# A change to a kernel

A Trainium2 kernel in Tile. Each change is traced through the code before it is run; then its result is given, and at the end why.

## The inputs

From the reference program:

~~~python
D_MODEL = 1024
BATCH = 1
SEQ = 256
DEPTH = 2
CHUNK = 64
EPS = 1e-6
POOL_WINDOWS = (2, 4, 8, 16)
POOL_GROUP = D_MODEL // 4
POOL_WIDTH = 4 * POOL_GROUP
SGU_LEN = 128
SGU_HEAD_DIM = 128
SGU_WIDTH = D_MODEL
SGU_HEADS = SGU_WIDTH // SGU_HEAD_DIM
GLA_HEADS = 4
GLA_KW = D_MODEL // 2
GLA_VW = D_MODEL
GLA_DK = GLA_KW // GLA_HEADS
GLA_DV = GLA_VW // GLA_HEADS
GLA_RANK = 16
GLA_TAU = 16.0
SB_HEAD_DIM = 128
SB_WIDTH = D_MODEL
SB_HEADS = SB_WIDTH // SB_HEAD_DIM
SB_QBLOCK = 128
EVEN_SIZES = (POOL_WIDTH, SGU_WIDTH, SGU_WIDTH, POOL_WIDTH + SGU_WIDTH)
ODD_SIZES = (GLA_KW, GLA_KW, GLA_VW, GLA_RANK, SB_WIDTH, SB_WIDTH, SB_WIDTH, GLA_VW + SB_WIDTH)
EVEN_IN = sum(EVEN_SIZES)
ODD_IN = sum(ODD_SIZES)
EVEN_MIX = POOL_WIDTH + SGU_WIDTH
ODD_MIX = GLA_VW + SB_WIDTH
N_EVEN = (DEPTH + 1) // 2
N_ODD = DEPTH // 2
DEPTH_2 = 1
MIX_WIDTH = D_MODEL
D_CONV = MIX_WIDTH // 2
D_SSM = MIX_WIDTH - D_CONV
CONV_HEAD_DIM = 64
CONV_HEADS = D_CONV // CONV_HEAD_DIM
def setup_inputs(seed=0):
    out = dict(first_inputs(seed))
    for name, value in second_inputs(seed + 1).items():
        if name != "x":
            out[name + "_2"] = value
    return out
def setup_inputs(seed=0):
    import zlib
    import numpy as np
    out = dict(_drawn_inputs(seed))
    spreads = {}
    factors = {'pool_scale': 4.191,
     'sgu_norm_g': 8.0,
     'sgu_b': 3.499,
     'gla_gate_b': 8.0,
     'gla_norm_g': 8.0,
     'ffn1_norm_2': 7.069,
     'lambda_re_2': 64.0,
     'lambda_im_2': 22.832,
     'log_dt_2': 26.8,
     'ssm_b_re_2': 32.608,
     'ssm_b_im_2': 33.008,
     'ssm_c_re_2': 34.808,
     'ssm_c_im_2': 32.248,
     'glu_b_2': 28.426,
     'out_norm_conv_2': 27.477,
     'out_norm_ssm_2': 24.925,
     'ffn2_norm_2': 8.0}
    for name, (base, spread) in spreads.items():
        noise = np.random.default_rng([zlib.crc32(name.encode()), seed]).standard_normal(out[name].shape)
        drawn = base * np.exp(spread * noise) if base else spread * noise
        out[name] = __import__('jax').numpy.asarray(drawn.astype(out[name].dtype))
    for name, factor in factors.items():
        out[name] = (out[name] * factor).astype(out[name].dtype)
    return out
~~~

## The kernel

This version passes the check below. Parts that the changes do not touch are left out, as marked.

~~~python
import math
from collections import deque
from contextlib import ExitStack
from itertools import chain
import numpy as np
import concourse.bass as bass
import concourse.tile as tile
from concourse import mybir
from concourse._compat import with_exitstack
F32 = mybir.dt.float32
F32R = mybir.dt.float32r
U32 = mybir.dt.uint32
# ... lines 13 to 16 left out
D = 1024
T = 256
# ... lines 19 to 24 left out
for _n, _w in (
    ("c", 8), ("cond", 8),
    ("ada0_sc", 8), ("ada0_sh", 8), ("g0", 8),
# ... lines 28 to 34 left out
    ("sg", 1), ("nsg", 1), ("one", 1), ("mhalf", 2),
# ... lines 36 to 50 left out
def host_arrays(i):
# ... lines 52 to 54 left out
    a["x"] = i["x"].reshape(2, 128, D)
    w = i["even_in_w"][0]
    a["we"] = _units_in(np.concatenate([w[:, 2048:3072], w[:, 0:2048], w[:, 3072:]], 1))
# ... lines 58 to 60 left out
    s = w[:, 2064:5136].reshape(D, 3, 2, 512)
# ... lines 62 to 66 left out
    for n in ("1", "2"):
        wg = i[f"ffn{n}_w_gate_2"][0].reshape(D, NFF, 1, 256)
        wu = i[f"ffn{n}_w_up_2"][0].reshape(D, NFF, 1, 256)
        a[f"wf{n}"] = _units_in(np.concatenate([wg, wu], 2).reshape(D, 2 * DFF))
# ... lines 71 to 75 left out
    ada = i["ada_w"].reshape(2, D, 3, D)
    wm = i["w_mod_2"][0].reshape(D, 9, D)
# ... lines 78 to 80 left out
    ab = i["ada_b"].reshape(2, 3, D)
    bm = i["b_mod_2"][0].reshape(9, D)
    two = lambda v: np.concatenate([v.T, v.T], 0)
    val = {
        "c": _col(i["c"][0]), "cond": _col(i["cond_2"][0]),
        "ada0_sc": _col(ab[0, 1]), "ada0_sh": _col(ab[0, 0]), "g0": _col(i["norm_g"][0]),
# ... lines 87 to 100 left out
        "one": np.ones((128, 1), f), "mhalf": np.full((128, 2), -0.5, f),
    }
    a["cols"] = np.ascontiguousarray(np.concatenate([val[n].astype(f, copy=False) for n in COLS], 1))
    a["rows"] = np.stack([
        i["sgu_b"][0].reshape(D), i["final_g"], i["final_norm_2"]])
# ... lines 106 to 113 left out
    cst = [np.eye(128), np.ones((128, 128)), r[:, None] > r[None, :], sw, r[:, None] < r[None, :],
           (r[:, None] <= r[None, :]) & (r[:, None] // 64 == r[None, :] // 64),
           np.tile(np.arange(T) % 64 != 0, (128, 1))]
    a["cst"] = np.ascontiguousarray(np.concatenate([np.asarray(m, f) for m in cst], 1))
    t = np.arange(T)
    pt = np.zeros((4, T, T), f)
    for g, wd in enumerate(WINDOWS):
# ... lines 121 to 128 left out
def build(ctx, tc, I, out, dbg=None):
# ... lines 130 to 145 left out
    V, A, P, PE = nc.vector, nc.scalar, nc.gpsimd, nc.tensor
    ctx.enter_context(tc.manual_schedule())
    big = lambda shape, name: bigp.tile(shape, F32, tag="big", name=name)
    t2 = lambda shape, name: tp.tile(shape, F32, tag="t2", name=name)
    aux = lambda shape, name: paux.tile(shape, F32, tag="aux", name=name)
    bank = lambda shape, name: pacc.tile(shape, F32, tag="acc", name=name)
# ... lines 152 to 154 left out
    nc.sync.dma_start(cols, I["cols"])
    col = lambda n, j=None, w=1: (
        cols[:, COLS[n][0]:COLS[n][0] + COLS[n][1]] if j is None else cols[:, COLS[n][0] + j:COLS[n][0] + j + w])
    x = [xp.tile([128, D], F32, name=f"x{t}") for t in range(2)]
    cst = cp.tile([128, 6 * 128 + T], F32, name="cst")
    ident, ones, tri, swap, strict, glam = (cst[:, 128 * j:128 * j + 128] for j in range(6))
    cstart = cst[:, 768:768 + T]
# ... lines 162 to 164 left out
    c1, c2 = sil[:, 0:8], sil[:, 8:16]
    def row(n):
        r = bcp.tile([128, D], F32, tag="bc", name=f"row_{n}", bufs=1)
        j = ROWS.index(n)
        nc.sync.dma_start(r, I["rows"][j:j + 1, :].to_broadcast([128, D]))
# ... lines 170 to 189 left out
    after = clock.after
# ... lines 191 to 195 left out
    def silu(dst, src):
        A.activation(dst, src, AF.Silu)
        table[0] = None
    def split(dst_hi, dst_lo, src):
        A.activation(dst_hi, src, AF.Copy)
        V.tensor_tensor(dst_lo, src, dst_hi.bitcast(F32), ALU.subtract)
    class Stream:
# ... lines 203 to 206 left out
        def add(self, kind, src, use=None):
            self.items.append((kind, src, use))
        def load(self):
            while self.loaded < len(self.items) and len(self.raws) + self.held < self.RAW:
                src = self.items[self.loaded][1]
                raw = rawp.tile([128, 2048], F32, tag="raw", name="raw")
                if callable(src):
                    src(raw)
                else:
                    nc.sync.dma_start(raw, src)
                self.raws.append(raw)
                self.loaded += 1
        def one(self, defer=None):
            self.load()
            kind, _, use = self.items[self.at]
            self.at += 1
            raw = self.raws.popleft()
            if kind == "w":
                hi = hp.tile([128, 2048], F32R, tag="hi", name="hi")
                lo = hp.tile([128, 2048], F32R, tag="lo", name="lo")
                A.activation(hi, raw, AF.Copy)
                rest = lambda: V.tensor_tensor(lo, raw, hi.bitcast(F32), ALU.subtract)
                if defer is None:
                    rest()
                else:
                    defer.append(rest)
                    self.held += 1
                self.ready.append((hi, lo))
                self.live += 1
            elif kind == "f":
                self.ready.append(raw)
                self.held += 1
            else:
                use(raw)
            self.load()
        def tick(self, n, mods=True, defer=None):
            while n and self.at < len(self.items):
# ... lines 244 to 246 left out
                kind = self.items[self.at][0]
                if kind == "w" and self.live >= self.LIVE or kind == "f" and self.held >= self.RAW or (
                        kind == "m" and not mods):
                    return
                n -= kind != "f"
                self.one(defer)
        def take(self, n):
            while len(self.ready) < n:
                self.one()
            return [self.ready.popleft() for _ in range(n)]
# ... lines 257 to 261 left out
    S = Stream()
    def block(release=0, units=1, mods=True):
        S.done(release)
        clock.run()
        if mods:
            next(side[0], None)
        S.tick(units, mods)
        clock.n += 1
    side = [iter(())]
    mods, ssm = {}, {}
# ... lines 272 to 274 left out
            pending.popleft()()
    def mod(kind, b, cv, bias, name, g=None, half=False):
        st = {}
        def use(u):
            def run(raw):
                if u == 0:
                    settle(1)
                    st["acc"] = accp.tile([128, D], F32, tag="acc", name="macc")
                acc = st["acc"]
                for jj in range(2):
                    j = 2 * u + jj
                    src = raw[:, jj * D:(jj + 1) * D]
                    if j == 0:
                        A.activation(acc, src, AF.Copy, scale=cv[:, 0:1])
                    else:
                        V.scalar_tensor_tensor(acc, src, cv[:, j:j + 1], acc, ALU.mult, ALU.add)
                if u == 3:
                    pending.append(final)
                    after(4, lambda: settle(0 if pending and pending[0] is final else 1))
            return run
        def final():
            acc = st["acc"]
            if kind == "gate":
                G = bcp.tile([128, D], F32, tag="gate", name=f"G_{name}")
                for h in range(2):
                    c = slice(h * 512, h * 512 + 512)
                    ps = aux([128, 512], "pgate")
                    PE.matmul(ps, lhsT=ones, rhs=acc[:, c], start=True, stop=False)
                    for k in range(4):
                        PE.matmul(ps[:, k * 128:k * 128 + 128], lhsT=col(bias, 4 * h + k).to_broadcast([128, 128]),
                                  rhs=ident, start=False, stop=k == 3)
                    A.activation(G[:, c], ps, AF.Copy, scale=0.5 if half else 1.0)
                mods["G_" + name] = G
                return
            ps = aux([128, 8], "pcol")
            for k in range(8):
                PE.matmul(ps[:, k:k + 1], lhsT=acc[:, k * 128:(k + 1) * 128], rhs=ones[:, 0:1], start=True, stop=True)
            v = cp.tile([128, 8], F32, name=f"{kind}_{name}")
            mods[f"{kind}_{name}"] = v
            V.tensor_tensor(v, ps, col(bias), ALU.add)
            if kind == "S":
                V.scalar_tensor_tensor(v, v, 1.0, col(g), ALU.add, ALU.mult)
        return [("m", I["mod"][b, u], use(u)) for u in range(4)]
    def weave(ws, ms=(), *spans):
        at, k = [[] for _ in ws], 0
        for lo, hi, n in spans:
            for j in range(n):
                at[lo + (hi - lo) * j // n].append(ms[k])
                k += 1
        assert k == len(ms)
        for w, others in zip(ws, at):
            for it in others:
                S.add(*it)
            S.add(*w)
    def load_ssm(raw, n, h):
        nc.sync.dma_start(raw, ssm[n][h])
    W = lambda arr, us: [("w", arr[u], None) for u in us]
    chunk_units = lambda arr, cs: W(arr, [2 * c + h for c in cs for h in range(2)])
    first = {}
    def first_mod(kind, b, n):
# ... lines 335 to 367 stand in the diff
        ins, outs = ([chunk_units(w, [c + j]) for j in order] for w, c in ((win, c0), (wout, 0)))
        return ins[0] + ins[1] + outs[0] + ins[2] + outs[1] + ins[3] + outs[2] + outs[3]
    def ffn_order(wi, wd):
        o = chunk_units(wi, [0, 1])
        for c in range(2, NFF):
            o += chunk_units(wi, [c]) + W(wd, [c - 2])
        return o + W(wd, [NFF - 2, NFF - 1])
    weave([("f", I["poolw"][0], None)] + chunk_units(I["we"], range(EARLY, 6)) + gate_order(I["we"], 6, I["weo"], EG),
          mod("S", 3, c1, "ada1_sc", "o", g="g1") + mod("H", 4, c1, "ada1_sh", "o")
          + mod("gate", 2, c1, "ada0_g", "e") + mod("S", 6, c2, "m_sc1", "f1", g="n_f1"), (0, 16, 12), (16, 23, 4))
    weave(chunk_units(I["wo"], range(10)) + gate_order(I["wo"], 10, I["woo"], OG),
          mod("H", 7, c2, "m_sh1", "f1")
          + mod("gate", 5, c1, "ada1_g", "o") + mod("gate", 8, c2, "m_g1", "f1", half=True)
          + mod("S", 9, c2, "m_sc2", "m", g="n_mix") + mod("H", 10, c2, "m_sh2", "m"), (6, 30, 20))
    weave(ffn_order(I["wf1"], I["wd1"]), mod("gate", 11, c2, "m_g2", "m")
          + mod("S", 12, c2, "m_sc3", "f2", g="n_f2") + mod("H", 13, c2, "m_sh3", "f2"), (6, 27, 12))
    weave(chunk_units(I["wm"], range(3)))
    for n, then in (("dW", chunk_units(I["wm"], [3])), ("dV", [])):
        for h in range(2):
            S.add("f", lambda raw, n=n, h=h: load_ssm(raw, n, h))
        weave(then)
    weave(W(I["glu"], [0]) + W(I["wmo"], range(4)))
    weave(ffn_order(I["wf2"], I["wd2"]), mod("gate", 14, c2, "m_g3", "f2", half=True), (6, 27, 4))
    wg = cp.tile([128, 8, 16], F32, name="wglr")
    wgh, wgl = (cp.tile([128, 8, 16], F32R, name=n) for n in ("wglrh", "wglrl"))
    def rstd_of(ss):
        w, parts = ss.shape[1], ss.shape[2]
        ms = sp.tile([128, w], F32, tag="ms", name="ms")
        if parts == 2:
            P.tensor_scalar(ms, ss[:, :, 0], ss[:, 0, 1:2], EPS, ALU.add, ALU.add)
        else:
            P.tensor_scalar(ms, ss[:, :, 0], EPS, None, ALU.add)
        r = sp.tile([128, w], F32, tag="rstd", name="rstd")
        P.tensor_tensor(r, ms, cols[:, COLS["mhalf"][0]:COLS["mhalf"][0] + w], ALU.pow)
        return r
    def sumsq(src, ss, n=D):
        junk = tp.tile([128, D], F32, tag="xn", name="junk", bufs=1)
        A.activation(junk[:, 0:src.shape[-1]], src, AF.Square, scale=1.0 / math.isqrt(n), accum_out=ss)
    def new_ss(w=1, parts=1):
        return sp.tile([128, w, parts], F32, tag=f"ss{w}{parts}", name="ss")
    def norm_a(t, ss):
        r = rstd_of(ss)
        xn = tp.tile([128, D], F32, tag="xn", name="xn", bufs=1)
        V.tensor_scalar(xn, x[t], r, None, ALU.mult)
        return xn
    def norm_b(xn, alloc=None):
        ps = [(alloc or aux)([128, 4, 128], "pT") for _ in range(2)]
        for k in range(8):
            PE.transpose(ps[k // 4][:, k % 4, :], xn[:, k * 128:(k + 1) * 128], ident)
        return ps
    def norm_c(t, ps, name):
        Sc, H = mods["S_" + name], mods["H_" + name]
        hs = [t2([128, 4, 128], "hT") for _ in range(2)]
        for k in range(4):
            A.activation(hs[0][:, k, :], ps[0][:, k, :], AF.Identity, scale=Sc[:, k:k + 1], bias=H[:, k:k + 1])
            V.tensor_scalar(hs[1][:, k, :], ps[1][:, k, :], Sc[:, 4 + k:5 + k], H[:, 4 + k:5 + k], ALU.mult, ALU.add)
        for hf in range(2):
            split(xh[:, hf * 4:hf * 4 + 4, tslice(t)], xl[:, hf * 4:hf * 4 + 4, tslice(t)], hs[hf])
    def mm3(ps, ah, al, bh, bl, start, stop):
        PE.matmul(ps, lhsT=ah, rhs=bh, start=start, stop=False)
        PE.matmul(ps, lhsT=ah, rhs=bl, start=False, stop=False)
        PE.matmul(ps, lhsT=al, rhs=bh, start=False, stop=stop)
    def tok(us, t, wait=False, mid=None, mods=True, steps=None):
        ps = mmt([128, 512], "ptok")
        ks = [(k, us[k // 4], slice((k % 4) * 512, (k % 4) * 512 + 512)) for k in range(8)]
        if wait:
            for k, (hi, _), c in ks:
                PE.matmul(ps, lhsT=xh[:, k, tslice(t)], rhs=hi[:, c], start=k == 0, stop=False)
                PE.matmul(ps, lhsT=xl[:, k, tslice(t)], rhs=hi[:, c], start=False, stop=False)
            for k, (_, lo), c in ks:
                PE.matmul(ps, lhsT=xh[:, k, tslice(t)], rhs=lo[:, c], start=False, stop=k == 7)
        else:
            for k, (hi, lo), c in ks:
# ... lines 441 to 444 left out
                if k == 4 and mid is None and steps is None:
                    S.done(t)
                    S.tick(1, mods)
                mm3(ps, xh[:, k, tslice(t)], xl[:, k, tslice(t)], hi[:, c], lo[:, c], k == 0, k == 7)
        return ps
    class Chan:
        def __init__(self, us, q, wait=False):
            self.ps = mmt([128, 2, T], "pchan")
            self.todo = deque()
            for j in range(2):
                three = [[], [], []]
                for k in range(8):
# ... lines 457 to 459 left out
                    for n, (a, b) in enumerate(((hi[:, c], xh), (hi[:, c], xl), (lo[:, c], xh))):
# ... lines 461 to 465 left out
                self.todo += [(j, a, b, n == 0, n == 23) for n, (j, a, b) in enumerate(order)]
        def run(self, n=16):
            for _ in range(min(3 * n, len(self.todo))):
# ... lines 469 to 476 left out
    def first_two(post, mid=None):
# ... lines 478 to 483 left out
        for j in range(2):
            post(j, 1, tok(us[j], 1, mods=j == 1 or mid is None))
# ... lines 486 to 496 left out
    class Out:
        def __init__(self):
            self.acc = [[bank([128, 512], f"acc{t}{h}") for h in range(2)] for t in range(2)]
            self.started = [False, False]
        def unit(self, t, u, yh, yl, last=False):
            hi, lo = u
            for k in range(2):
                for h in range(2):
                    c = slice(k * D + h * 512, k * D + h * 512 + 512)
                    mm3(self.acc[t][h], yh[:, k, :], yl[:, k, :], hi[:, c], lo[:, c], not self.started[t] and k == 0,
                        last and k == 1)
            self.started[t] = True
        def finish(self, t, gate):
            ss = new_ss(1, 2)
            for h in range(2):
                c = slice(h * 512, h * 512 + 512)
                tmp = t2([128, 512], "otmp")
                V.tensor_tensor(tmp, self.acc[t][h], gate[:, c], ALU.mult)
# ... lines 515 to 517 left out
    def y_split(y, yh, yl):
        ps = aux([128, 2, 128], "pyT")
# ... lines 520 to 522 left out
    class Next:
        def __init__(self, name, pre=None):
            self.name, self.pre, self.ps = name, pre, None
        def a(self, t, ss):
            if self.pre is not None:
                ss = self.pre(t, ss)
            self.xn = norm_a(t, ss)
        def b(self, t):
            norm_c(t, norm_b(self.xn), self.name)
    def tail(op, parts, gname, nxt):
        settle()
        G = mods["G_" + gname]
# ... lines 535 to 537 left out
        for t in range(2):
            for j, (u, y) in enumerate(parts):
# ... lines 540 to 553 left out
            nxt.a(t, ss)
            block(0, t, False)
    def gated(order, mix, gname, nxt, begin=None):
        ys, us = [], [None]
        def gate(n):
            q = n % 2
            if q == 0:
                us[0] = S.take(2)
            ps = chan(us[0], q)
            y = t2([128, 2, T], "y")
            silu(y, ps)
            V.tensor_tensor(y, y, mix(order[n // 2], q), ALU.mult)
            ys.append([yp.tile([128, 2, T], F32R, tag=g, name=g) for g in ("yh", "yl")])
            split(*ys[n], y)
            block(2 * q, 1 + q)
        part = lambda n, t: [v[:, :, tslice(t)] for v in ys[n]]
        for n in range(3):
            gate(n)
            if n == 1 and begin is not None:
                begin()
        op = Out()
        for n in range(3, 8):
            u = S.take(1)[0]
            for t in range(2):
                op.unit(t, u, *part(n - 3, t))
                block(t)
            gate(n)
        parts = [(S.take(1)[0], [part(n, t) for t in range(2)]) for n in range(5, 8)]
        tail(op, parts, gname, nxt)
    def show(n):
        if dbg is not None:
            for t in range(2):
                nc.sync.dma_start(dbg[n][t], x[t])
    def even(nxt):
        v, a = ([big([128, D], f"{n}{t}") for t in range(2)] for n in "va")
        def vnorm(t, r):
            V.tensor_scalar(v[t], v[t], r, None, ALU.mult)
        def post_v(j, t, ps):
            A.activation(v[t][:, j * 512:j * 512 + 512], ps, AF.Copy)
            if j == 1:
                ss = new_ss()
                sumsq(v[t], ss[:, 0])
                r = rstd_of(ss)
                after(1, lambda: vnorm(t, r))
        def post_a(j, t, ps):
            A.activation(a[t][:, j * 512:j * 512 + 512], ps, AF.Copy)
            if t == 1:
                after(1, lambda: pool1(j))
        pss = [[bank([128, 512], "ptok") if c < 2 else mmt([128, 512], "ptok") for _ in range(2)] for c in range(EARLY)]
        def half(c, n):
            hi, lo = S.take(1)[0]
            for t in range(2):
                for w in (hi, lo):
                    for k in range(4):
                        cs = slice(k * 512, k * 512 + 512)
                        for xx in ((xh, xl) if w is hi else (xh,)):
                            PE.matmul(pss[c][t], lhsT=xx[:, 4 * n + k, tslice(t)], rhs=w[:, cs],
                                      start=n == 0 and w is hi and k == 0 and xx is xh, stop=n == 1 and w is lo and k == 3)
                if n == 1:
                    post_v(c, t, pss[c][t]) if c < 2 else post_a(0, t, pss[c][t])
# ... lines 614 to 623 stand in the diff
                        channel_multiplier=-1)
        sb = row("sgu_b").rearrange("p (h s) -> p h s", s=128)
        pt = big([128, 2, 4, 128], "pt")
        nc.sync.dma_start(pt, I["pt"].rearrange("p (t g s) -> p t g s", t=2, g=4))
        pc = cp.tile([128, 4, 16], F32, name="pcorner")
        nc.sync.dma_start(pc, I["pcorner"])
        for c in range(EARLY):
            half(c, 1)
        def sgu(j, q):
            ps = aux([128, 2, T], "psgu")
            z = t2([128, 2, T], "z")
            for h in range(2):
                hh = 4 * j + 2 * q + h
                for t in range(2):
                    PE.matmul(ps[:, h, tslice(t)], lhsT=v[t][:, hh * 128:hh * 128 + 128], rhs=sw[:, hh, :], start=True,
                              stop=True)
            for h in range(2):
                hh = 4 * j + 2 * q + h
                V.scalar_tensor_tensor(z[:, h, :].rearrange("p (t s) -> p t s", t=2),
                                       ps[:, h, :].rearrange("p (t s) -> p t s", t=2), col("sgu_g", hh),
                                       sb[:, hh:hh + 1, :].to_broadcast([128, 2, 128]), ALU.mult, ALU.add)
            s_ = slice(2 * q, 2 * q + 2)
            V.tensor_tensor(u[j][:, s_, :], u[j][:, s_, :], z, ALU.mult)
        st = {}
        def pool1(gp):
            pTt = big([128, 4, T], "pT")
            for gg in range(2):
                g = 2 * gp + gg
                ps = bank([128, 2, T], "ppool")
                for ct in range(2):
                    cs = slice(g * 256 + ct * 128, g * 256 + ct * 128 + 128)
                    PE.matmul(ps[:, ct, 0:128], lhsT=a[0][:, cs], rhs=pt[:, 0, g, :], start=True, stop=True)
                    PE.matmul(ps[:, ct, 128:256], lhsT=a[1][:, cs], rhs=pt[:, 1, g, :], start=True, stop=False)
                    PE.matmul(ps[:, ct, 128:144], lhsT=a[0][:, cs], rhs=pc[:, g, :], start=False, stop=True)
                A.activation(pTt[:, gg * 2:gg * 2 + 2, :], ps, AF.Copy)
            after(1, lambda: pool2(gp, pTt))
        ya = [None, None]
        def pool2(gp, pTt):
            pw = st["pw"].rearrange("p (g k d) -> p g k d", g=4, k=2)
            ya[gp] = big([128, 4, T], "ya")
            for gg in range(2):
                ps = bank([128, 2, T], "pya")
                for dt in range(2):
                    for ct in range(2):
                        PE.matmul(ps[:, dt, :], lhsT=pw[:, 2 * gp + gg, ct, dt * 128:dt * 128 + 128],
                                  rhs=pTt[:, gg * 2 + ct, :], start=ct == 0, stop=ct == 1)
                for dt in range(2):
                    k = 2 * gg + dt
                    A.activation(ya[gp][:, k, :], ps[:, dt, :], AF.Copy, scale=col("pool_s", 4 * gp + k))
            if gp == 1:
                S.free(1)
        st["pw"] = S.take(1)[0]
        by_token(lambda t, ps: post_a(1, t, ps))
        u = [big([128, 4, T], f"u{j}") for j in range(2)]
        for j in range(2):
            def post_u(q, ps):
                A.activation(u[j][:, 2 * q:2 * q + 2, :], ps, AF.Copy)
                after(1, lambda j=j: sgu(j, q))
            by_channel(post_u)
        gated(EG, lambda c, q: (ya + u)[c][:, 2 * q:2 * q + 2, :], "e", nxt)
    def odd(nxt_in, nxt):
        gw = bcp.tile([16, 768], F32, tag="bc", name="gatew", bufs=1)
        nc.sync.dma_start(gw[:, 0:512], I["gatew"])
        glr = gw[:, 512:768]
        v = [big([128, D], f"gv{t}") for t in range(2)]
        def post_v(j, t, ps):
            A.activation(v[t][:, j * 512:j * 512 + 512], ps, AF.Copy)
        first_two(post_v, nxt_in)
        ps = aux([16, T], "pglr")
        for k in range(8):
            mm3(ps, wgh[:, k, :], wgl[:, k, :], xh[:, k, :], xl[:, k, :], k == 0, k == 7)
        A.activation(glr, ps, AF.Copy)
        sq = [[None, None], [None, None]]
        def post_cm(w, hf):
            def post(q, ps):
                if q == 0:
                    sq[hf][w] = big([128, 4, T], "sqk")
                A.activation(sq[hf][w][:, 2 * q:2 * q + 2, :], ps, AF.Copy)
# ... lines 702 to 704 left out
        def decay():
            B, l = st["B"], st["l"] = big([128, 4, T], "bcum"), big([128, 4, T], "lsig")
            for hp_ in range(2):
                ps = aux([128, 2, T], "pdec")
# ... lines 709 to 711 left out
                for h in range(2):
                    hh = 2 * hp_ + h
                    V.tensor_scalar(B[:, hh, :], ps[:, h, :], col("gate_b", hh), None, ALU.add)
            A.activation(l, B, AF.Abs)
            after(1, decay2)
        def decay2():
            B, l = st["B"], st["l"]
            log_exp()
            A.activation(l, l, AF.Exp, scale=-1.0)
            A.activation(l, l, AF.Ln, bias=1.0)
# ... lines 722 to 725 left out
        def decay3():
            B, l = st["B"], st["l"]
            eP = st["q"] = big([128, 4, T], "eP")
            A.activation(eP, B, AF.Exp, scale=1.0 / 16)
# ... lines 730 to 733 left out
        def decay4():
            B, l = st["B"], st["l"]
            A.activation(l, l, AF.Exp, scale=1.0 / 16)
            A.activation(B, B, AF.Exp, scale=-1.0 / 16)
# ... lines 738 to 749 left out
        def post_k(p, ps):
# ... lines 751 to 753 left out
            if p == 1:
                att = st["att"] = big([128, 2, 4, 128], "att")
                P.memset(att, 0.0)
                after(1, gla_att)
        def gla_att():
            q, kb, l, att = st["q"], st["kb"], st["l"], st["att"]
            ke = st["ke"] = [yp.tile([128, 4, 128], F32, tag=n, name="ke") for n in ("yh", "yl")]
            for t in range(2):
                ps = aux([128, 4, 128], "pke")
                for h in range(4):
                    PE.transpose(ps[:, h, :], l[:, h, tslice(t)], ident)
                A.activation(ke[t], ps, AF.Copy)
            for t in range(2):
                ps = bank([128, 4, 128], "patt")
# ... lines 768 to 772 left out
        def gla_state(hp_):
            ke = st["ke"]
            Sx = st["S"] = [t2([128, 2, 256], "state") for _ in range(3)]
            for n in range(3):
                t, po = n // 2, (n % 2) * 64
                ps = aux([128, 2, 256], "pst")
# ... lines 779 to 782 left out
                if n == 0:
                    A.activation(Sx[0], ps, AF.Copy)
# ... lines 785 to 790 left out
        def gla_out(hp_):
            q, Sx, att = st["q"], st["S"], st["att"]
            for t in range(2):
                ps = bank([128, 2, 256], "pgo")
# ... lines 795 to 821 left out
        def gla_turn(hp_):
            ps = [aux([128, 2, T], "pyT") for _ in range(2)]
# ... lines 824 to 828 left out
            for k in range(4):
                A.activation(yc[hp_][k // 2][:, k % 2, :], ps[k // 2][:, k % 2, :], AF.Copy,
                             scale=col("gla_g", 4 * hp_ + k))
# ... lines 832 to 837 left out
        def sb_z(i):
            hf, h = i // 4, i % 4
            z = aux([128, 384], "pz")
# ... lines 841 to 845 left out
            A.activation(l, z, AF.Abs, scale=sc)
            A.activation(l, l, AF.Exp, scale=-1.0)
            A.activation(l, l, AF.Ln, bias=1.0)
# ... lines 849 to 854 left out
        def sb_after(i):
            lb, lm = hd[i]
            pa = aux([128, 384], "paft")
            PE.matmul(pa[:, 0:256], lhsT=tri, rhs=lm[:, 0:256], start=True, stop=False)
            PE.matmul(pa[:, 128:256], lhsT=ones, rhs=lm[:, 256:384], start=False, stop=True)
# ... lines 860 to 864 left out
        def sb_out(i):
            hf, h = i // 4, i % 4
            lb = hd.pop(i)[0]
            if h == 0:
                po[hf] = [bank([128, 2, T], f"psb{q}") for q in range(2)]
# ... lines 870 to 873 left out
            if h == 3:
                yd[hf] = sv[hf].rearrange("p t (k s) -> p (t k) s", s=T)
                for q in range(2):
                    A.activation(yd[hf][:, 2 * q:2 * q + 2, :], po[hf][q], AF.Copy)
# ... lines 878 to 885 left out
        def post_sv(hf):
            def post(t, ps):
                if t == 0:
                    sv[hf] = big([128, 2, 512], "sv")
                    if hf == 0:
                        after(0, sb)
                A.activation(sv[hf][:, t, :], ps, AF.Copy)
# ... lines 893 to 897 left out
        next(tables)
        by_token(post_sv(1), True)
        def begin():
            side[0] = tables
# ... lines 902 to 940 left out
    def reduce(E, dst, src, tmp):
        E.tensor_scalar(tmp, src, 1.0 / (2.0 * math.pi), MAGIC, ALU.mult, ALU.add)
        E.tensor_scalar(tmp, tmp, MAGIC, None, ALU.subtract)
        for j, c in enumerate((C1, C2, C3)):
            if E is P:
                q = ssm["tq"]
                E.tensor_scalar(q, tmp, -c, None, ALU.mult)
                E.tensor_tensor(dst, q, dst if j else src, ALU.add)
            else:
                E.scalar_tensor_tensor(dst, tmp, -c, dst if j else src, ALU.mult, ALU.add)
        E.tensor_scalar(dst, dst, 3.1415925, -3.1415925, ALU.min, ALU.max)
    def ssm_first():
        keep, work = (bcp.tile([128, D], F32, tag="gate", name=n) for n in ("par", "parw"))
# ... lines 954 to 960 left out
        dt, a, ea, em, th, ph, tm, s1, s2, oc, co, nr, den = (tile_s() for _ in range(13))
        ssm["tq"] = tile_s()
        log_exp()
        A.activation(dt, col("ldt"), AF.Exp)
        mul(a, col("lre"), dt)
        mul(th, col("lim"), dt)
        A.activation(ea, a, AF.Exp)
        A.activation(r8, a, AF.Exp, scale=8.0)
        yield
        reduce(P, ph, th, tm)
        mul(den, col("lre"), col("lre"))
        mul(tm, col("lim"), col("lim"))
# ... lines 973 to 975 left out
        A.activation(em, a, AF.Tanh, scale=0.5)
        A.activation(s1, ph, AF.Sin)
        A.activation(s2, ph, AF.Sin, scale=0.5)
# ... lines 979 to 1005 left out
        mul(fr, nr, col("lre"))
        mul(tm, ni, col("lim"))
        P.tensor_tensor(fr, fr, tm, ALU.add)
        mul(fi, ni, col("lre"))
        mul(tm, nr, col("lim"))
        P.tensor_tensor(fi, fi, tm, ALU.subtract)
        P.tensor_scalar(fi, fi, col("sg"), None, ALU.mult)
        mul(fr, fr, den)
        mul(fis, fi, den)
        P.tensor_scalar(pi, pi, col("sg"), None, ALU.mult)
# ... lines 1016 to 1024 left out
        for h in range(2):
# ... lines 1026 to 1031 left out
            A.activation(tmp, C_, AF.Sin, scale=0.5)
# ... lines 1033 to 1035 left out
            V.tensor_scalar(S_, S_, col("nsg"), None, ALU.mult)
            for j, v in enumerate((C_, S_)):
# ... lines 1038 to 1041 left out
    def outer(dst, d0, nd, m1, p1, m2, p2, gs):
# ... lines 1043 to 1046 left out
        tt = (big if nd > 1 else t2)(sh, "ssm_t")
# ... lines 1048 to 1050 left out
    def bc_pair(j):
        r = big([128, 2, 32, 16], "ssm_bc")
        nc.sync.dma_start(r, I["bc"][:, 2 * j:2 * j + 2].rearrange("p f (g c) -> p f g c", g=32))
        return r
    def ssm_in():
        par = big([128, 22 * G], "par")
# ... lines 1057 to 1063 left out
        bb = big([128, 2, 32, 16], "ssm_bb")
# ... lines 1065 to 1083 left out
        for gq in range(4):
            Wt = big([128, 8, 8, 16], "ssm_W")
# ... lines 1086 to 1088 left out
            for q in range(2):
                ps = aux([128, 4, 128], "pWT")
# ... lines 1091 to 1093 left out
                A.activation(WT, ps.rearrange("p g s -> p (g s)"), AF.Copy)
                c = (gq % 2) * D + q * 512
                A.dma_start(dW[gq // 2][:, c:c + 512], WT)
    def ssm_out():
# ... lines 1098 to 1101 left out
        V.tensor_scalar(ef, ef, col("nsg"), None, ALU.mult)
# ... lines 1103 to 1107 left out
        for gq in range(5):
            if gq < 4:
                vv, v0 = big([128, 8, 8, 16], "ssm_V"), t2([128, 8, 1, 16], "ssm_v0")
                gs = slice(gq * 8, gq * 8 + 8)
                yield from outer(vv, 1, 8, E1, pr3, E2, pi3, gs)
                for _ in outer(v0, 0, 1, E1, pr3, E2, pi3, gs):
                    pass
                c = (gq % 2) * D
                P.dma_start(dV[gq // 2][:, c:c + D], vv.rearrange("p g d c -> p (g d c)"))
            yield
            yield
            if gq < 4:
                for q in range(2):
                    ps = aux([16, 4, 128], "pK")
# ... lines 1122 to 1128 left out
                    A.activation(kk, ps, AF.Copy)
# ... lines 1130 to 1137 left out
        C_, S_, R = (big([128, G, 32], n) for n in ("rotC", "rotS", "R8"))
        for j, v in enumerate((C_, S_)):
# ... lines 1140 to 1145 left out
    def mixer(nxt_in, nxt):
        C_, S_, R = ssm["C"], ssm["S"], ssm["R"]
# ... lines 1148 to 1150 left out
        ur = big([128, 8, 4, 32], "ur")
        b = big([128, 2, 512], "b")
# ... lines 1153 to 1160 left out
        def u_copy(ps):
            ut = t2([128, 512], "ut")
            A.activation(ut, ps, AF.Copy)
            return ut
        def u_turn(t, ut):
            ps = aux([128, 4, 128], "puT")
# ... lines 1167 to 1169 left out
            src = ps.rearrange("p q (k s) -> p q k s", s=8)
            A.activation(dst[:, 0:2], src[:, 0:2], AF.Copy)
            V.tensor_copy(dst[:, 2:4], src[:, 2:4])
        st = {}
        def u_chunks():
            Z = st["Z"] = big([128, 8, 8, 16], "Z")
            for h in range(2):
                ps = aux([128, 4, 8, 16], "puZ")
# ... lines 1178 to 1181 left out
                if h == 0:
                    A.activation(dst, ps, AF.Copy)
                else:
                    V.tensor_copy(dst, ps)
        def u_steps():
            U2 = st["U2"] = big([128, 8, 4, 32], "U2")
            for h in range(2):
                ps = bank([128, 4, 4, 32], "puS")
# ... lines 1190 to 1193 left out
                if h == 0:
                    A.activation(dst, ps, AF.Copy)
# ... lines 1196 to 1202 left out
        tz = [yp.tile([128, 4, 128], F32, tag=g, name="taps") for _ in range(3) for g in ("yh", "yl")]
        for n in range(6):
            nc.sync.dma_start(tz[n], ssm["dT"][:, 4 * n:4 * n + 4, :])
        A.activation(b[:, 0, :], tok(ub, 0, mid=nxt_in), AF.Copy)
        rest = tp.tile([128, 8, 128], F32, tag="xn", name="taps", bufs=1)
# ... lines 1208 to 1215 left out
        ps = tok(ub, 1, steps={1: turn_1, 3: u_chunks, 6: u_steps})
        A.activation(b[:, 1, :], ps, AF.Copy)
# ... lines 1218 to 1225 left out
        V.tensor_scalar(hb, col("glu_b"), 0.5, None, ALU.mult)
        V.tensor_scalar(gain, col("on_ssm"), 0.25, None, ALU.mult)
        bT = big([128, 4, T], "bT")
        def b_turn(p):
            ps = aux([128, 2, T], "pbT")
# ... lines 1231 to 1234 left out
            A.activation(bT[:, 2 * p:2 * p + 2, :], ps, AF.Copy)
        def post_c(q, ps):
            A.activation(cc[:, 2 * q:2 * q + 2, :], ps, AF.Copy)
        def rotate(h):
            ps = aux([128, 16, 32], "pswap")
# ... lines 1240 to 1253 left out
        def to_states(h, w, n, between):
            ps = bank([128, 16, 32], "pB")
# ... lines 1256 to 1260 left out
        def from_states(h, between):
            pr = slice(64 * h, 64 * h + 64)
            pv = [bank([128, 4, 128], "pv") for _ in range(2)]
            for g8 in range(8):
# ... lines 1265 to 1270 left out
                if g8 % 4 == 3:
                    A.activation(Zy.rearrange("p s g c -> p g s c")[pr, g8 - 3:g8 + 1],
                                 pv[g8 // 4][pr].rearrange("p g (s c) -> p g s c", c=16), AF.Copy)
                if g8 in between:
                    between[g8]()
        def y_turn(h):
            pr = slice(64 * h, 64 * h + 64)
            ps = st["y", h] = aux([128, 8, 2, 32], "py")
# ... lines 1279 to 1282 left out
        c0, c1 = Chan(uc, 0), Chan(uc, 1)
# ... lines 1284 to 1286 left out
        Bt = big([128, 32, 32], "Bt")
        A.activation(Bt[:, hs(0), :], ps0, AF.Copy)
# ... lines 1289 to 1294 left out
        cc = big([128, 4, T], "cc")
        A.activation(Bt[:, hs(1), :], ps1, AF.Copy)
# ... lines 1297 to 1300 left out
        c1.run(3)
        turn(1)
        c1.run(6)
        back(0)
        post_c(1, c1.run())
        S.done(2)
        later()()
        Zy = big([128, 8, 8, 16], "Zy")
        def scaled(p, src, g, h_, l_):
            for j in range(2):
                A.activation(h_[p][:, j, :], src[:, 2 * p + j, :], AF.Copy, scale=g[:, 2 * p + j:2 * p + j + 1])
            def low():
                for j in range(2):
                    ct = 2 * p + j
                    V.scalar_tensor_tensor(l_[p][:, j, :], src[:, ct, :], g[:, ct:ct + 1], h_[p].bitcast(F32)[:, j, :],
                                           ALU.mult, ALU.subtract)
            return low
        def conv(p, ps):
# ... lines 1319 to 1321 left out
            w = lambda i, j: col("conv_w", i * 4 + 2 * p + j)
            for j in range(2):
                A.activation(yc[:, j, :], cc[:, 2 * p + j, :], AF.Copy, scale=w(2, j))
# ... lines 1325 to 1331 left out
            low = scaled(p, cc, col("on_conv"), mh, ml)
# ... lines 1333 to 1335 left out
        def squares(p, src, junk):
            junk.append(t2([128, 2, T], "junk3"))
            A.activation(junk[p], src[:, 2 * p:2 * p + 2, :], AF.Square)
        def half_norm(junk, n):
            ps = aux([128, 2], "pss")
            for t in range(2):
                for ct in range(4):
                    PE.matmul(ps[:, t:t + 1], lhsT=junk[ct // 2][:, ct % 2, tslice(t)], rhs=ones[:, 0:1],
# ... lines 1344 to 1346 left out
            P.tensor_tensor(r, ms, col("mhalf"), ALU.pow)
            return ms, r
        def unit(t, u, k, h_, l_, start=False, stop=False, mid=None):
            hi, lo = u
            for kk in range(2):
                for h in range(2):
                    c = slice(kk * D + h * 512, kk * D + h * 512 + 512)
                    mm3(acc[t][h], h_[k][:, kk, tslice(t)], l_[k][:, kk, tslice(t)], hi[:, c], lo[:, c],
# ... lines 1355 to 1357 left out
        def finish(t):
            ss = new_ss(1, 2)
            for h in range(2):
                c = slice(h * 512, h * 512 + 512)
                tmp = t2([128, 512], "otmp")
                V.scalar_tensor_tensor(tmp, acc[t][h], rc[:, t:t + 1], mods["G_m"][:, c], ALU.mult, ALU.mult)
# ... lines 1364 to 1366 left out
        un, g1 = big([128, 4, T], "un"), big([128, 4, T], "gelu")
        gh, gl = ([None, None] for _ in range(2))
        def gelu(p):
            s = slice(2 * p, 2 * p + 2)
            for j in range(2):
                ct = 2 * p + j
                V.scalar_tensor_tensor(un[:, ct, :].rearrange("p (k s) -> p s k", s=8), ur[:, :, ct, :], col("ssm_d", ct),
                                       st["y", p][:, :, j, :], ALU.mult, ALU.add)
            A.activation(g1[:, s, :], un[:, s, :], AF.Square, scale=math.sqrt(0.044715))
            yield
            V.scalar_tensor_tensor(g1[:, s, :], g1[:, s, :], 1.0, un[:, s, :], ALU.add, ALU.mult)
            A.activation(g1[:, s, :], g1[:, s, :], AF.Tanh, scale=math.sqrt(2.0 / math.pi))
            yield
            V.scalar_tensor_tensor(g1[:, s, :], g1[:, s, :], 1.0, un[:, s, :], ALU.add, ALU.mult)
            gh[p], gl[p] = (bigp.tile([128, 2, T], F32R, tag="big", name=n) for n in ("gh", "gl"))
            A.activation(gh[p], g1[:, s, :], AF.Copy)
# ... lines 1383 to 1385 left out
        def both(order, **gens):
            for n in order:
                next(gens[n])
# ... lines 1389 to 1399 left out
        mh, ml = ([yp.tile([128, 2, T], F32R, tag=g, name=g) for _ in range(2)] for g in ("yh", "yl"))
# ... lines 1401 to 1418 left out
        w0, w1 = S.take(2)
        acc = [[bank([128, 512], f"acc{h}") for h in range(2)] for _ in range(2)]
        mh2, ml2 = ([bigp.tile([128, 2, T], F32R, tag="big", name=n) for _ in range(2)] for n in ("mh", "ml"))
        for p in range(2):
            ps = mmt([128, 2, T], "pglu")
            for j in range(2):
                ct = 2 * p + j
                for k in range(4):
                    c = slice(k * 512 + ct * 128, k * 512 + ct * 128 + 128)
                    mm3(ps[:, j, :], ghi[:, c], glo[:, c], gh[k // 2][:, k % 2, :], gl[k // 2][:, k % 2, :], k == 0,
                        k == 3)
            for j in range(2):
                ct = 2 * p + j
                A.activation(un[:, ct, :], ps[:, j, :], AF.Tanh, scale=0.25, bias=hb[:, ct:ct + 1])
                V.scalar_tensor_tensor(g1[:, ct, :], un[:, ct, :], 1.0, g1[:, ct, :], ALU.add, ALU.mult)
            squares(p, g1, js)
        S.done(1)
        lo_3 = later()
        unit(0, w0, 0, mh, ml, start=True)
        mc, rc = half_norm(jc, 512)
        sc = sp.tile([128, 2], F32, tag="ratio", name="ratio", bufs=1)
        P.tensor_tensor(sc, mc, rc, ALU.mult)
        lo_2()
        unit(1, w0, 0, mh, ml, start=True)
        S.done(1)
        lo_a = later()
        rg = half_norm(js, 512 * 16)[1]
        P.tensor_tensor(sc, sc, rg, ALU.mult)
        lo_3()
        def scale_g():
            ps = aux([128, T], "pratio")
            for t in range(2):
                PE.matmul(ps[:, tslice(t)], lhsT=sc[:, t:t + 1].to_broadcast([128, 128]), rhs=ident, start=True, stop=True)
            for p in range(2):
                for ct in (2 * p, 2 * p + 1):
                    V.scalar_tensor_tensor(un[:, ct, :], g1[:, ct, :], gain[:, ct:ct + 1], ps, ALU.mult, ALU.mult)
                split(mh2[p], ml2[p], un[:, 2 * p:2 * p + 2, :])
        unit(0, w1, 1, mh, ml, mid=scale_g)
        settle()
        ws = S.take(2)
        unit(0, ws[0], 0, mh2, ml2)
        lo_a()
        unit(0, ws[1], 1, mh2, ml2, stop=True)
        ss = finish(0)
        nxt.a(0, ss)
        unit(1, w1, 1, mh, ml)
        S.done(1)
        lo_b = later()
        unit(1, ws[0], 0, mh2, ml2)
        S.done(1)
        nxt.b(0)
        lo_b()
        lo_c = later()
        unit(1, ws[1], 1, mh2, ml2, stop=True)
        S.done(1)
        ss = finish(1)
        lo_c()
        nxt.a(1, ss)
        S.tick(1, False)
        block(0, 0, False)
# ... lines 1479 to 1512 stand in the diff
    no, nf1, nm, nf2 = (Next(n) for n in ("o", "f1", "m", "f2"))
    def final_g(t, ss):
        r = rstd_of(ss)
        V.scalar_tensor_tensor(x[t], x[t], r, fg[0], ALU.mult, ALU.mult)
        ss = new_ss()
        sumsq(x[t], ss[:, 0])
        return ss
    class Last:
        def a(self, t, ss):
            r = rstd_of(ss)
            for h in range(2):
                c = slice(h * 512, h * 512 + 512)
                V.scalar_tensor_tensor(x[t][:, c], x[t][:, c], r, fg[0][:, c], ALU.mult, ALU.mult)
                nc.sync.dma_start(out[t][:, c], x[t][:, c])
# ... lines 1527 to 1533 stand in the diff
    after(30, lambda: fg.__setitem__(0, row("final_g")))
    odd(lambda: no.b(1), nf1)
    show("x2")
    side[0] = chain(side[0], ssm_out())
    ffn("f1", lambda: nf1.b(1), nm)
    for _ in side[0]:
        pass
    show("x3")
    mixer(lambda: nm.b(1), nf2)
    show("x4")
    after(4, lambda: fg.__setitem__(0, row("final_2")))
    ffn("f2", lambda: nf2.b(1), Last())
@with_exitstack
def kernel_body(ctx: ExitStack, tc: tile.TileContext, I: dict, out: bass.AP):
    build(ctx, tc, I, out)
def kernel(**inputs):
    import concourse.bacc as _bacc
    from concourse.bass_utils import run_bass_kernel_spmd as _run
    nc = _bacc.Bacc("TRN2", target_bir_lowering=False, num_devices=1)
    host = host_arrays(inputs)
    arrays = {f"in_{k}_dram": v for k, v in host.items()}
    I = {
        k: nc.dram_tensor(f"in_{k}_dram", v.shape, mybir.dt.from_np(v.dtype), kind="ExternalInput").ap()
        for k, v in host.items()
    }
    out = nc.dram_tensor("out_0_dram", (2, 128, D), F32, kind="ExternalOutput").ap()
    with tile.TileContext(nc) as tc:
        kernel_body(tc, I, out)
    r = _run(nc, [arrays], core_ids=[0])
    return r.results[0]["out_0_dram"].reshape(1, T, D)
~~~

## The check

Each version is built for the chip and then run in the instruction-level simulator with its race detector on. The run must end, and the outputs must be finite and agree with the reference within bounds. A version can fail by a data race, a semaphore race, a deadlock, NaN or inf, wrong values, a read of memory that it has not written, or a refusal by the build. The simulator fills memory that was never written with NaN and refuses most reads of bytes that still belong to an earlier tile. Tile gives a tile its slot at its first write; tiles of one tag take their slots in the order in which the code first writes them, while other ready work may be reordered; a deadlock over slots is found when the kernel is built.

## Change 1, to the kernel above

~~~diff
--- before.py
+++ after.py
@@ -335,33 +335,25 @@
         def use(kh):
             def run(raw):
                 if kind not in first:
-                    first[kind] = big([128, D], "macc")
+                    first[kind] = aux([128, 2, 2, 4], "pfirst")
                     mods[kind + "_e"] = cp.tile([128, 8], F32, name=kind + "_e")
-                acc = first[kind][:, n * 512:n * 512 + 512]
-                for jj in range(4):
-                    j = 4 * kh + jj
-                    src = raw[:, jj * 512:jj * 512 + 512]
-                    if j == 0:
-                        A.activation(acc, src, AF.Copy, scale=c1[:, 0:1])
-                    else:
-                        V.scalar_tensor_tensor(acc, src, c1[:, j:j + 1], acc, ALU.mult, ALU.add)
+                for k in range(4):
+                    for jj in range(4):
+                        c, j = jj * 512 + k * 128, 4 * kh + jj
+                        PE.matmul(first[kind][:, n, kh, k:k + 1], lhsT=raw[:, c:c + 128], rhs=c1[:, j:j + 1],
+                                  start=jj == 0, stop=jj == 3)
             return run
         return [("m", I["mod"][b, 2 * n + kh], use(kh)) for kh in range(2)]
-    def first_final(kind, n, bias):
-        ps = aux([128, 4], "pcol")
-        for k in range(4):
-            c = n * 512 + k * 128
-            PE.matmul(ps[:, k:k + 1], lhsT=first[kind][:, c:c + 128], rhs=ones[:, 0:1], start=True, stop=True)
+    def first_add(kind, n):
         v = mods[kind + "_e"][:, 4 * n:4 * n + 4]
-        V.tensor_tensor(v, ps, col(bias, 4 * n, 4), ALU.add)
+        V.tensor_tensor(v, first[kind][:, n, 0], col("ada0_s" + ("c" if kind == "S" else "h"), 4 * n, 4), ALU.add)
+        V.tensor_tensor(v, first[kind][:, n, 1], v, ALU.add)
         if kind == "S":
             V.scalar_tensor_tensor(v, v, 1.0, col("g0", 4 * n, 4), ALU.add, ALU.mult)
     EARLY = 3
-    for n in range(2):
-        for it in first_mod("S", 0, n) + first_mod("H", 1, n):
-            S.add(*it)
-        for it in W(I["we"], [2 * c + n for c in range(EARLY)]):
-            S.add(*it)
+    w0, w1 = (W(I["we"], [2 * c + n for c in range(EARLY)]) for n in range(2))
+    for it in first_mod("S", 0, 0) + first_mod("H", 1, 0) + w0 + first_mod("S", 0, 1) + first_mod("H", 1, 1) + w1:
+        S.add(*it)
     EG = (2, 3, 0, 1)
     OG = (2, 0, 1, 3)
     def gate_order(win, c0, wout, order):
@@ -614,10 +606,16 @@
                     block(t)
             if n == 0:
                 S.done(1)
+        S.one()
         first_half(0)
+        S.one()
+        S.one()
         for c in range(EARLY):
             half(c, 0)
+            S.one()
+        S.one()
         first_half(1)
+        nc.sync.dma_start(cst[:, 256:], I["cst"][:, 256:])
         sw = big([128, 8, 128], "sguw")
         nc.sync.dma_start(sw, I["sguw"])
         P.affine_select(sw, sw, pattern=[[0, 8], [1, 128]], compare_op=ALU.is_ge, fill=0.0, base=0,
@@ -1479,34 +1477,31 @@
     ss0 = [new_ss(1, 1) for _ in range(2)]
     for t in range(2):
         nc.sync.dma_start(x[t], I["x"][t])
-    nc.sync.dma_start(cst, I["cst"])
+    nc.sync.dma_start(cst[:, 0:256], I["cst"][:, 0:256])
     S.load()
-    setup = ssm_first()
-    next(setup)
+    side[0] = ssm_first()
+    next(side[0])
     silu(sil, cols[:, 0:16])
     for t in range(2):
         sumsq(x[t], ss0[t][:, 0])
     rs0 = [rstd_of(ss0[t]) for t in range(2)]
     xT = [big([128, 4, T], "xT") for _ in range(2)]
     for t in range(2):
-        S.one()
         xn = tp.tile([128, D], F32, tag="xn", name="xn", bufs=1)
         V.tensor_scalar(xn, x[t], rs0[t], None, ALU.mult)
-        for n, ps in enumerate(norm_b(xn)):
+        for n, ps in enumerate(norm_b(xn, bank)):
             A.activation(xT[n][:, :, tslice(t)], ps, AF.Copy)
+    for _ in range(4):
+        S.one()
     def first_half(n):
-        for i in range(2 if n == 0 else 4):
-            S.one()
-            if i == 0 and n == 0 or i == 2:
-                first_final("S", n, "ada0_sc")
-        first_final("H", n, "ada0_sh")
-        Sc, H = mods["S_e"], mods["H_e"]
+        first_add("S", n)
+        first_add("H", n)
+        Sc, H = (mods[kind + "_e"][:, 4 * n:4 * n + 4] for kind in "SH")
         for k in range(4):
-            j = 4 * n + k
             if k % 2 == 0:
-                A.activation(xT[n][:, k, :], xT[n][:, k, :], AF.Identity, scale=Sc[:, j:j + 1], bias=H[:, j:j + 1])
+                A.activation(xT[n][:, k, :], xT[n][:, k, :], AF.Identity, scale=Sc[:, k:k + 1], bias=H[:, k:k + 1])
             else:
-                V.tensor_scalar(xT[n][:, k, :], xT[n][:, k, :], Sc[:, j:j + 1], H[:, j:j + 1], ALU.mult, ALU.add)
+                V.tensor_scalar(xT[n][:, k, :], xT[n][:, k, :], Sc[:, k:k + 1], H[:, k:k + 1], ALU.mult, ALU.add)
         for k in range(0, 4, 2):
             split(xh[:, 4 * n + k:4 * n + k + 2, :], xl[:, 4 * n + k:4 * n + k + 2, :], xT[n][:, k:k + 2, :])
     nc.sync.dma_start(wg, I["wglr"])
@@ -1527,7 +1522,6 @@
         def b(self, t):
             pass
     fg = [None]
-    side[0] = setup
     even(no)
     show("x1")
     nf1.pre = final_g
~~~

### Trace

1. Hunks in order.
- `first_mod`: `first[kind]` moves from SBUF tag "big" `[128, D]` to PSUM tag "aux" `[128, 2, 2, 4]`; the ScalarE/VectorE sum becomes 16 matmuls per unit.
- `first_final` becomes `first_add`: no "pcol" tile, two VectorE adds from PSUM, bias name built from `kind`.
- Stream fill: the same items through `w0, w1`.
- `even`: seven new `S.one()` calls; DMA of `cst[:, 256:]` after `first_half(1)`.
- Prologue: DMA narrowed to `cst[:, 0:256]`; `setup` becomes `side[0]`; `norm_b(xn, bank)` moves the transposes from "aux" to "acc"; `S.one()` leaves the t loop, four follow it.
- `first_half`: no `S.one()`; `Sc`, `H` sliced to four columns, indexed by k.
- `side[0] = setup` removed.

2. Stream order. Old loop: n=0 adds S(0,kh0), S(0,kh1), H(0,kh0), H(0,kh1), W[0,2,4]; n=1 adds S, S, H, H, W[1,3,5]. The new concatenation gives the same 14 items: 0–3 "m", 4–6 "w", 7–10 "m", 11–13 "w", then item 14 is "f" (`poolw`). Identical.

3. Consumption by hand. No `block` runs before `half(c, 1)`, since `block(t)` sits under `if n == 1`.
- Prologue: four calls, items 0–3, `at`=4.
- `S.one()` before `first_half(0)`: item 4, `live`=1.
- Two calls: items 5, 6, `live`=3, `ready` holds three.
- c=0: `take(1)` pops item 4 without calling `one`; `S.done(1)`; `S.one()` runs item 7. c=1: item 8. c=2: item 9.
- The last `S.one()` runs item 10, `at`=11.
- `first_half(1)` therefore follows all four n=1 "m" units. `half(c, 1)` takes item 11 onward as before.
The count closes exactly: 4+1+2+3+1 = 11.

4. Do three live weight units fit? `one()` does not test `LIVE`. Items 4, 5, 6 each write a "hi" and a "lo" tile in the code before any matmul of `half` reads item 4, so with three slots per tag none of these writes has to wait for `half`. The bufs of `hp` and `LIVE` are left out. The printed code offers bounds: `gated` takes `parts = [(S.take(1)[0], ...) for n in range(5, 8)]`, three units held together into `tail`, with the gate's units released by `block(2 * q, 1 + q)`. `mixer` holds `w1` and `ws = S.take(2)` together as well. Three units are thus held together already. "raw" slots stay bounded by `len(self.raws) + self.held < self.RAW`; each raw is consumed when `one` runs.

5. Arithmetic of the new matmul. Old: `acc[p, col] = Σ_j raw[p, jj*512+col]·c1[p, j]`, then `lhsT=acc[:, c:c+128]`, `rhs=ones[:, 0:1]` sums over p. New: `out[m] = Σ_p raw[p, c+m]·c1[p, j]`, `c = jj*512 + k*128`, summed over jj. First trip kh=0, k=0, jj=0: c=0, j=0. Middle kh=0, k=2, jj=1: c=768, j=1. Last kh=1, k=3, jj=3: c=1920, ends at 2048, j=7. In bounds, and the two kh halves add in `first_add`. Both operands are fp32 SBUF tiles, output `[128, 1]` fp32 in PSUM, the same operand form as the "pcol" matmul with a one-column `rhs`, and within one bank.

6. Written-bits. The Trainium skill, "PSUM — Partial Sum Buffer", states that a first matmul clears the bits of the whole bank on the quadrants it writes but leaves the data, and that two groups open at once in the same bank × quadrant cannot both use `first_mm`. Here k is the outer loop and jj the inner: the group for column (n, kh, k) has `start=jj == 0`, three adds and ends before the next start. Column index 8n+4kh+k runs 0 to 15, each written by one group. Later starts clear bits of finished columns, which are only read. "S" and "H" are separate tiles in separate banks. No partial sum is lost.

7. Reads of `first[kind]`. `first_add(kind, 0)` reads `[:, 0, 0]` and `[:, 0, 1]`, columns 0–7, written by items 0–3. `first_add(kind, 1)` reads columns 8–15, written by items 7–10. Each `tensor_tensor` has one PSUM input only, the other being `col(...)` or `v` in SBUF, which meets that page's one-PSUM-input rule. Names resolve to "ada0_sc" and "ada0_sh". The VectorE reads of columns 0–7 and the PE writes of columns 8–15 share a bank of one tensor; Tile serialises same-bank pairs of two engines within a tensor. The VectorE chain on `v` is a tracked read-after-write.

8. PSUM slots, a possible deadlock? Both "pfirst" tiles live from item 0 or 2 to `first_half(1)`, taking two "aux" slots. `norm_b` writes two "aux" tiles, but each could be released in turn, so the bufs of `paux` is the deciding number and is left out. `gla_turn` allocates `[aux(...) for _ in range(2)]`, and its body is partly left out. Inside the window no other "aux" tile is written: `first_final` is gone, no `block` advances `side[0]` or the clock, and `half` uses "acc" and `mmt`. Even the order S-first, H-second needs both alive, since "S" is read again at n=1; the pair form throughout points to two slots, unconfirmed.

9. "acc" tag. `norm_b(xn, bank)` writes two `[128, 4, 128]` fp32 tiles per t, 2048 bytes, one bank each; four in all, each freed after `A.activation(xT[n]..., ps, AF.Copy)`. `pss` then takes four "acc" tiles, first written in `half(0, 0)` and `half(1, 0)`, after those copies, which depend on nothing later. No cycle.

10. Split load of `cst`. Columns 0–255 are `ident` and `ones`; width is 768+256 = 1024. Before the second DMA only `ident` is read, by the transposes. `tri`, `swap`, `strict`, `glam`, `cstart` are read in `odd` and `mixer`, traced later. Does `ssm_first` read `swap` early? Up to its first `yield` it reads only `col(...)`; later segments advance in `block`, first called in `half(0, 1)`, after `nc.sync.dma_start(cst[:, 256:], ...)`. The reader is traced after its writer, so Tile orders it.

11. `side[0]`. `side = [iter(())]` is defined earlier; assigning the generator sooner changes nothing because no `block` runs in the prologue. Any further use of `setup` in left-out lines cannot be seen; the diff removes all three printed uses.

12. `first_half` indices. `Sc[:, k:k+1]` on the slice `4n:4n+4` is column 4n+k, the old j. `mods["S_e"]` and `mods["H_e"]` exist after items 0 and 2. For n=0 columns 4–7 are unwritten and unread.

13. New neighbours. On ScalarE the copies of items 5, 6 follow the splits into `xh`; on PE the item 7–9 matmuls sit between `half` calls, in banks apart from the open `pss` groups. The open groups in `pss[c][t]` keep their bits. The removed "macc" tiles only ease tag "big".

14. Weighing. No printed line yields a fault. The riskiest new access is the 16-column accumulation in "pfirst", closed by the inner jj loop with `start=jj == 0, stop=jj == 3`, and its shared-bank reads, closed by Tile's same-bank serialisation. The remaining exposure is slot counts for "aux" and "hi"/"lo", left out, which would show as a build-time deadlock. The forecast is a pass.

Verdict before the run: it passes the check (chance of passing: 80 in 100).

### Result

The version passed the check.

## Why change 1 passed

A near version read memory that it had not written, or went out of bounds:

~~~text
RuntimeError: Attempt to read data for psum tensor pfirst_173 (id: 5) accessed memory that's uninitialized
~~~

From that version to this one:

~~~diff
--- before.py
+++ after.py
@@ -607,7 +607,12 @@
             if n == 0:
                 S.done(1)
+        S.one()
         first_half(0)
+        S.one()
+        S.one()
         for c in range(EARLY):
             half(c, 0)
+            S.one()
+        S.one()
         first_half(1)
         nc.sync.dma_start(cst[:, 256:], I["cst"][:, 256:])
~~~

The change moved the `S.one()` calls out of `first_half`, so the prologue and `even` must now run every "m" item before `first_add` reads its columns. In the stream, items 0–3 and 7–10 are "m" and items 4–6 are "w". The prologue's four calls cover `first_half(0)`. The seven calls in `even` (1+2+3+1) bring `at` to 11, so items 7–10 have written columns 8–15 of both "pfirst" tiles before `first_half(1)`. There is no slack, because the last `S.one()` runs item 10.

The near version lacks all seven. Each `half(c, 0)` calls `S.take(1)`, which runs one item, 4, 5 or 6, and stops. No printed line advances further, since `block(t)` sits under `if n == 1`. `first_add("S", 1)` then reads `first[kind][:, n, 0]`, columns 8–11, before any matmul writes them. The message names a PSUM tensor `pfirst_173` read uninitialized. It does not name the reader, which is likely this `tensor_tensor`.

The rule comes from the code: a stream item's `use` runs only when `one()` reaches it, so the matmuls in it are traced only then. On the chip (not run), the Trainium skill, "PSUM — Partial Sum Buffer", says PSUM keeps earlier data, so the n=1 scale and shift would take stale values.

The trace in hindsight. Step 2 is false in one detail: item 14 is an "m" item, not "f". The span `(0, 16, 12)` puts the first `mod("S", 3, ...)` unit in `at[0]`, and `weave` adds it before `poolw`, which is item 15. The count up to item 10 is unaffected. Step 3 decided it: 4+1+2+3+1 = 11 places items 7–10 before `first_half(1)`, and step 7 tied those items to columns 8–15. Step 14 ranked the accumulation flags as riskiest, while the near version broke at the consumption count. Steps 4 and 8 rested on left-out `bufs`; step 8 guessed two "aux" slots from the pair form. The build found no slot deadlock, which settles both. Step 11 rested on left-out uses of `setup`, and step 10 on left-out readers of `cst`; the build and the simulator run raised neither.

To carry over. When a change moves the calls that advance a deferred work queue, number the items and count the calls up to each reader. Confirm that the item which writes the reader's columns has already been run.
